# A change to a kernel

A Trainium2 kernel in raw Bass. Each change is traced through the code before it is run; then its result is given, and at the end why.

## The inputs

From the reference program:

~~~python
D_MODEL = 1024
BATCH = 1
SEQ = 256
DEPTH = 1
CHUNK = 64
Q_BLOCK = 128
RET_HEADS = 4
RET_HEAD_DIM = 128
RET_WIDTH = RET_HEADS * RET_HEAD_DIM
FOX_HEADS = 8
FOX_HEAD_DIM = 64
FOX_WIDTH = FOX_HEADS * FOX_HEAD_DIM
MIX_WIDTH = RET_WIDTH + FOX_WIDTH
IN_PROJ_WIDTH = 4 * RET_WIDTH + 3 * FOX_WIDTH + FOX_HEADS
ROPE_BASE = 10000.0
N_EXPERTS = 32
TOP_K = 4
D_FF = D_MODEL
SWIGLU_ALPHA = 1.702
SWIGLU_LIMIT = 7.0
EXPERT_BLOCK = 256
RMS_EPS = 1e-5
GN_EPS = 1e-5
kernel_name = "hybrid_retention_fox_moe_block"
_drawn_inputs = setup_inputs
def setup_inputs(seed: int = 0) -> dict:
    key = jax.random.key(seed)
    ks = jax.random.split(key, 14)
    f32 = jnp.float32
    x = jax.random.normal(ks[0], (BATCH, SEQ, D_MODEL), f32)
    norm_mix_g = 1.0 + 0.02 * jax.random.normal(ks[1], (DEPTH, D_MODEL), f32)
    w_in = jax.random.normal(ks[2], (DEPTH, D_MODEL, IN_PROJ_WIDTH), f32) * D_MODEL ** -0.5
    b_forget = jax.random.uniform(ks[3], (DEPTH, FOX_HEADS), f32, minval=1.0, maxval=6.0)
    w_out = jax.random.normal(ks[4], (DEPTH, MIX_WIDTH, D_MODEL), f32) * MIX_WIDTH ** -0.5
    norm_ffn_g = 1.0 + 0.02 * jax.random.normal(ks[5], (DEPTH, D_MODEL), f32)
    w_router = jax.random.normal(ks[6], (DEPTH, D_MODEL, N_EXPERTS), f32) * D_MODEL ** -0.5
    b_router = 0.01 * jax.random.normal(ks[7], (DEPTH, N_EXPERTS), f32)
    w_exp_in = jax.random.normal(ks[8], (DEPTH, N_EXPERTS, D_MODEL, 2 * D_FF), f32) * D_MODEL ** -0.5
    b_exp_in = 0.01 * jax.random.normal(ks[9], (DEPTH, N_EXPERTS, 2 * D_FF), f32)
    w_exp_out = jax.random.normal(ks[10], (DEPTH, N_EXPERTS, D_FF, D_MODEL), f32) * D_FF ** -0.5
    b_exp_out = 0.01 * jax.random.normal(ks[11], (DEPTH, N_EXPERTS, D_MODEL), f32)
    norm_final_g = 1.0 + 0.02 * jax.random.normal(ks[12], (D_MODEL,), f32)
    return {"x": x, "norm_mix_g": norm_mix_g, "w_in": w_in, "b_forget": b_forget,
            "w_out": w_out, "norm_ffn_g": norm_ffn_g, "w_router": w_router,
            "b_router": b_router, "w_exp_in": w_exp_in, "b_exp_in": b_exp_in,
            "w_exp_out": w_exp_out, "b_exp_out": b_exp_out, "norm_final_g": norm_final_g}
def setup_inputs(seed=0):
    import zlib
    import numpy as np
    out = dict(_drawn_inputs(seed))
    spreads = {}
    factors = {'b_exp_in': 8.0, 'b_exp_out': 8.0, 'norm_final_g': 2.886}
    for name, (base, spread) in spreads.items():
        noise = np.random.default_rng([zlib.crc32(name.encode()), seed]).standard_normal(out[name].shape)
        drawn = base * np.exp(spread * noise) if base else spread * noise
        out[name] = __import__('jax').numpy.asarray(drawn.astype(out[name].dtype))
    for name, factor in factors.items():
        out[name] = (out[name] * factor).astype(out[name].dtype)
    return out
~~~

## The kernel

This version passes the check below. Parts that the changes do not touch are left out, as marked.

~~~python
from contextlib import ExitStack
import numpy as np
import concourse.bass as bass
from concourse import mybir
F32 = mybir.dt.float32
BF16 = mybir.dt.bfloat16
I32 = mybir.dt.int32
U32 = mybir.dt.uint32
ALU = mybir.AluOpType
ACT = mybir.ActivationFunctionType
AX = mybir.AxisListType
P = 128
SEQ, DM = 256, 1024
TT = SEQ // P
KC = DM // P
NW = 512
RET_HEADS, RET_D = 4, 128
FOX_HEADS, FOX_D = 8, 64
CHUNK = 64
EXPERTS, TOP_K = 32, 4
SLOTS = 64
ROUNDS = SEQ // SLOTS
UNPICKED = 1024.0
RMS_EPS = GN_EPS = 1e-5
LIMIT, ALPHA = 7.0, 1.702
# ... lines 26 to 32 stand in the diff
    CONST_AT[_name] = (_n, _w)
    _n += _w
CONST_W = _n
def constant_table():
    t = np.zeros((P, CONST_W), np.float32)
    def put(name, a):
        at, w = CONST_AT[name]
        t[:a.shape[0], at:at + w] = a.reshape(a.shape[0], w)
# ... lines 41 to 54 left out
    for key0, query0, at, n in ((0, 0, 0, SEQ), (P, P, SEQ, P)):
# ... lines 56 to 61 left out
    ids = np.arange(SLOTS)
    none = np.full(SLOTS, 0.5)
    put("slot_ids", np.broadcast_to(np.concatenate([ids, none, none, ids]), (P, 4 * SLOTS)).astype(np.float32))
    put("expert_ids", np.broadcast_to(np.arange(EXPERTS), (P, EXPERTS)).astype(np.float32))
# ... lines 66 to 71 stand in the diff
    + [("fq0", "act"), ("fq1", "act"), ("fz", "dve"), ("fk0", "act"), ("fk1", "act")]
    + [("fqT0", "dve"), ("fqT1", "dve")]
    + [("rq0", "dve"), ("rq1", "dve"), ("fkT0", "act"), ("fkT1", "act")]
# ... lines 75 to 77 left out
    + [("rqT0", "dve"), ("rqT1", "dve"), ("rkT0", "act"), ("rkT1", "act")]
    + [("rv0", "act"), ("rv1", "act")]
    + [(f"pT{g}", "dve" if g % 2 else "act") for g in range(6)]
# ... lines 81 to 92 stand in the diff
          ("fv", 3072, 0), ("rv", 1024, 1), ("rg", 1536, 2)]
FZ_COL = 3584
SLOT_OF = {name: s for name, _, s in CHUNKS}
OUT_ORDER = [4, 5, 6, 7, 0, 1, 2, 3]
ARENA = {
# ... lines 98 to 101 left out
    "rqT": (12288, 1024), "rkT": (13312, 1024),
    "rv": (14336, 1024), "rg": (15360, 1024), "augq": (14336, 1024), "augk": (15360, 1024),
    "eg": (16384, 1024), "on": (17408, 1024),
# ... lines 105 to 114 stand in the diff
RING_W2 = KC * 2 * DM
RING_W = RING_W2 + KC * DM
def build(nc, x, norm_mix_g, w_in, b_forget, w_out, norm_ffn_g, w_router, b_router,
          w_exp_in, b_exp_in, w_exp_out, b_exp_out, norm_final_g, table, out):
    with ExitStack() as ctx:
        def sb(name, shape, dt=F32):
            return ctx.enter_context(nc.sbuf_tensor(name, shape, dt))
        def sem(name):
            return ctx.enter_context(nc.semaphore(name))
        ring = sb("ring", [P, RING_W])
        arena = sb("arena", [P, ARENA_W])
        const = sb("const", [P, CONST_W])
# ... lines 127 to 134 stand in the diff
        causal_h = sb("causal_h", [P, P], BF16)
        b_fox = sb("b_fox", [FOX_HEADS, 1])
        w_rt = sb("w_rt", [P, KC, EXPERTS])
        b_rt = sb("b_rt", [P, EXPERTS])
        ss = sb("ss", [P, 2 * TT])
        negmax = sb("negmax", [P, TT * FOX_HEADS])
        psum_p = sb("psum_p", [P, TT * FOX_HEADS])
        rsum_p = sb("rsum_p", [P, TT * FOX_HEADS])
        stats = sb("stats", [P, RET_HEADS, 6])
        mv = sb("mv", [P, RET_HEADS, 2])
        root_of = sb("root_of", [P, 14])
# ... lines 146 to 151 stand in the diff
        gate4 = sb("gate4", [P, TT, TOP_K])
        gsum = sb("gsum", [P, TT])
        negtop = sb("negtop", [P, TT])
        picked = sb("picked", [P, TT, EXPERTS], BF16)
# ... lines 156 to 158 left out
        most = sb("most", [1, 1], I32)
        sel = sb("sel", [P, TT, SLOTS], BF16)
        sel_row = sb("sel_row", [3 * EXPERTS, SLOTS], BF16)
        psum = ctx.enter_context(nc.psum_tensor("psum", [P, BANKS, NW], F32))
        def area(name, *shape):
            at, w = ARENA[name]
            v = arena[:, at:at + w]
            if len(shape) == 2:
                v = v.rearrange("p (a b) -> p a b", a=shape[0])
            if len(shape) == 3:
                v = v.rearrange("p (a b c) -> p a b c", a=shape[0], b=shape[1])
            return v
        def c(name):
            at, w = CONST_AT[name]
            return const[:, at:at + w]
# ... lines 174 to 180 stand in the diff
        rq, rk, rv, rg, eg, on = (area(n, TT, NW) for n in ("rq", "rk", "rv", "rg", "eg", "on"))
        fqT, fkTe, fkTo = (area(n, 4, SEQ) for n in ("fqT", "fkTe", "fkTo"))
        rqT, rkT = (area(n, RET_HEADS, SEQ) for n in ("rqT", "rkT"))
        rot = area("rot", 2, NW)
        rsc = area("rsc", RET_HEADS, 384)
        augq, augk = (area(n).bitcast(BF16).rearrange("p (h t) -> p h t", h=FOX_HEADS) for n in ("augq", "augk"))
        zwork = area("zwork", 7, SEQ)
        z_parts = area("z_parts").bitcast(BF16)[0:FOX_HEADS, :].rearrange("p (s t) -> p s t", s=6)
        onehot, gated = (area(n).rearrange("p (t j e) -> p t j e", t=TT, j=TOP_K) for n in ("onehot", "gated"))
# ... lines 190 to 196 stand in the diff
        bias, bias_rest = area("bias"), area("bias_rest")
        bias_rows, bias_part = area("bias_rows").bitcast(BF16), area("bias_part").bitcast(BF16)
        xT = area("xT", KC, SLOTS)
        gm, lc, lg, sg, act, y = (area(n) for n in ("gm", "lc", "lg", "sg", "act", "y"))
        actT, cab = area("actT", 4, P), area("cab", 4, P)
        gs = area("gs", TT, 4 * SLOTS)
        result = area("result", TT, DM)
# ... lines 204 to 208 left out
        x_in, const_in, tables_in, gain_in, small_in = ([sem(f"x_in{t}") for t in range(TT)], sem("const_in"),
                                                        sem("tables_in"), sem("gain_in"), sem("small_in"))
        halves_ready = sem("halves_ready")
        chunk_in = {name: sem(f"{name}_in") for name, _, _ in CHUNKS}
        wout_in = [sem(f"wout_in{j}") for j in range(2)]
        bias_in, gains_in, aug_in = sem("bias_in"), sem("gains_in"), sem("aug_in")
        psum_full = sem("psum_full")
        freed = {"act": sem("freed_by_act"), "dve": sem("freed_by_dve")}
        dve_done, act_done = sem("dve_done"), sem("act_done")
        xn_ready, aug_zero, gate_f, neg_f = sem("xn_ready"), sem("aug_zero"), sem("gate_f"), sem("neg_f")
        z_abs, z_ln = sem("z_abs"), sem("z_ln")
# ... lines 220 to 225 stand in the diff
        w1_in = [sem(f"w1_in{k}") for k in range(KC)]
        w2_in = [sem(f"w2_in{k}") for k in range(KC)]
        w1_used, w2_used = sem("w1_used"), sem("w2_used")
        sel_ready, gath_done, xT_ready = sem("sel_ready"), sem("gath_done"), sem("xT_ready")
        row_ready, rows_used = sem("row_ready"), sem("rows_used")
        h_ready, gm_ready, lc_ready, lg_ready, sg_ready, a_ready = (
            sem("h_ready"), sem("gm_ready"), sem("lc_ready"), sem("lg_ready"), sem("sg_ready"), sem("a_ready"))
# ... lines 233 to 239 stand in the diff
        x_dram = x[0].rearrange("(t p) d -> p t d", p=P)
        out_dram = out[0].rearrange("(t p) d -> p t d", p=P)
# ... lines 242 to 259 stand in the diff
        block = ctx.enter_context(nc.Block())
        def rounds(eng, body):
            need = eng.alloc_register(f"need_{eng.engine.name}")
            eng.reg_mov(need, SLOTS)
            with eng.Fori(0, ROUNDS) as r:
                with eng.If(eng.snap(need) > r * SLOTS):
                    body(r)
                    eng.wait_ge(routed, 1)
                    eng.reg_load(need, most[0:1, 0:1])
        @block.sync
        def _(sp):
# ... lines 271 to 273 left out
            for t in range(TT):
                sp.dma_start(acc[:, t, :], x_dram[:, t, :]).then_inc(x_in[t], 16)
# ... lines 276 to 280 left out
            for name, gone in (("fv", "fq1"), ("rv", "fk1"), ("rg", "rq1")):
                sp.wait_ge(psum_full, full(gone))
                load_chunk(name)
            def one_round(r):
                with sp.Fori(0, EXPERTS) as e:
# ... lines 286 to 289 left out
                    for k in range(KC):
                        if k < KC - 1:
                            sp.wait_ge(w2_used, (KC - 1) * i + k + 1)
                        else:
                            sp.wait_ge(psum_full, full("out3"))
                            sp.wait_ge(y_done, i + 1)
                        sp.dma_start(w2[:, k, :], w_exp_out[0, e, k * P:(k + 1) * P, :]).then_inc(w2_in[k], 16)
                for t in range(TT):
                    sp.wait_ge(final_ready, TT * r + t + 1)
                    sp.dma_start(out_dram[:, t, :], result[:, t, :]).then_inc(stored, 16)
# ... lines 300 to 303 left out
        def _(pool):
# ... lines 305 to 316 left out
            pool.wait_ge(psum_full, full("qk5"))
            for s in range(3):
                rows = bias[s * EXPERTS:(s + 1) * EXPERTS, :]
                pool.dma_start(rows[:, 0:2 * DM], b_exp_in[0]).then_inc(bias_in, 16)
                pool.dma_start(rows[:, 2 * DM:3 * DM], b_exp_out[0]).then_inc(bias_in, 16)
            n = 3 * EXPERTS
            pool.wait_ge(bias_in, 16 * 6)
            pool.wait_ge(psum_full, full("rs3"))
            nc.gpsimd.tensor_copy(bias_part[0:n, :], bias[0:n, :]).then_inc(pool_done, 1)
            pool.wait_ge(pool_done, 1)
            nc.gpsimd.tensor_tensor(bias_rest[0:n, :], bias[0:n, :], bias_part[0:n, :], ALU.subtract).then_inc(pool_done, 1)
            pool.wait_ge(psum_full, full("rg1"))
            pool.dma_start(area("g_ffn"), norm_ffn_g[0:1, :].to_broadcast([P, DM])).then_inc(gains_in, 16)
            pool.dma_start(area("g_final"), norm_final_g.rearrange("(a d) -> a d", a=1).to_broadcast([P, DM])) \
                .then_inc(gains_in, 16)
            pool.wait_ge(psum_full, full("pv1"))
# ... lines 333 to 343 stand in the diff
        def _(pe):
            mm = nc.tensor.matmul
            for first in (cT_done, rows_used, y_done):
                pe.sem_inc(first, 1)
            def transposes(name, pieces):
                for j, piece in enumerate(pieces):
                    ins = nc.tensor.transpose(bank(name)[:, j * P:(j + 1) * P], piece, ident)
                ins.then_inc(psum_full, 1)
            def project(name):
                pe.wait_ge(chunk_in[name], 16)
                for t in range(TT):
                    free_bank(pe, f"{name}{t}")
                    for k in range(KC):
                        ins = mm(bank(f"{name}{t}"), uT[:, k, t * P:(t + 1) * P], chunk_ap(name)[:, k, :],
# ... lines 358 to 365 stand in the diff
            pe.wait_ge(freed["act"], drained("uT2"))
            pe.wait_ge(freed["dve"], drained("uT3"))
# ... lines 368 to 371 left out
            ins.then_inc(psum_full, 1)
            project("fk")
            pe.wait_ge(freed["act"], drained("fq1"))
# ... lines 375 to 378 left out
            pe.wait_ge(freed["act"], drained("fk1"))
# ... lines 380 to 383 left out
            pe.wait_ge(freed["dve"], drained("fqT1"))
            pe.wait_ge(freed["act"], drained("fkT1"))
# ... lines 386 to 388 left out
            for g, (t, h0, nh, keys) in enumerate(QK_GROUPS):
# ... lines 390 to 398 left out
                ins.then_inc(psum_full, 1)
# ... lines 400 to 406 left out
            pe.wait_ge(psum_full, full("fv1"))
# ... lines 408 to 414 left out
            pe.wait_ge(freed["dve"], drained("rqT1"))
            pe.wait_ge(freed["act"], drained("rkT1"))
            for h in range(RET_HEADS):
                free_bank(pe, f"rs{h}")
                mm(bank(f"rs{h}")[:, 0:SEQ], rkT[:, h, 0:P], rqT[:, h, :], start=True, stop=True)
                mm(bank(f"rs{h}")[:, SEQ:384], rkT[:, h, P:SEQ], rqT[:, h, P:SEQ], start=True, stop=True) \
                    .then_inc(psum_full, 1)
            pe.wait_ge(psum_full, full("rv1"))
            pe.sem_inc(w1_used, 2)
            project("rg")
            pe.wait_ge(freed["act"], drained("pT4"))
            pe.wait_ge(freed["dve"], drained("pT5"))
            for g in range(2):
# ... lines 428 to 437 left out
                ins.then_inc(psum_full, 1)
            pe.wait_ge(psum_full, full("rg1"))
            pe.sem_inc(w1_used, 4)
            pe.wait_ge(freed["dve"], drained("rs3"))
            pe.wait_ge(freed["act"], drained("rv1"))
            for t in range(TT):
# ... lines 444 to 452 left out
                ins.then_inc(psum_full, 1)
            def out_chunk(j, t):
                for n in range(2):
                    ins = mm(bank(f"out{2 * t + n}"), mixT[:, OUT_ORDER[j], t * P:(t + 1) * P],
                             w2[:, j, n * NW:(n + 1) * NW], start=(j == 0), stop=(j == KC - 1))
                    if j == KC - 1:
                        ins.then_inc(psum_full, 1)
# ... lines 460 to 462 left out
            pe.wait_ge(freed["act"], drained("pv1"))
# ... lines 464 to 467 left out
            for t in range(TT):
                pe.wait_ge(ron_ready, t + 1)
                free_bank(pe, f"rT{t}")
                transposes(f"rT{t}", [on[:, t, h * P:(h + 1) * P] for h in range(RET_HEADS)])
            pe.wait_ge(freed["act"], drained("rT1"))
# ... lines 473 to 495 stand in the diff
            pos = bank("pos")
            mm(pos[:, 0:32], before_h[:, :], picked[:, 0, :], start=True, stop=True)
            mm(pos[:, 32:64], ones_h[:, :], picked[:, 0, :], start=True, stop=False)
            mm(pos[:, 32:64], before_h[:, :], picked[:, 1, :], start=False, stop=True)
            mm(pos[:, 64:96], ones_h[:, :], picked[:, 0, :], start=True, stop=False)
            mm(pos[:, 64:96], ones_h[:, :], picked[:, 1, :], start=False, stop=True).then_inc(psum_full, 1)
# ... lines 502 to 510 left out
            def combine(t):
                for half in range(2):
                    ins = mm(psum[:, CB + half, :], cab[:, 2 * half + t, :], y, start=True, stop=True)
                ins.then_inc(comb_done, 1)
            def one_round(r):
                g0 = r * (EXPERTS + 1)
# ... lines 517 to 523 stand in the diff
                    pe.wait_ge(xT_ready, g + 1)
                    pe.wait_ge(lc_ready, i + 1)
                    for k in range(KC):
# ... lines 527 to 573 left out
                pe.wait_ge(y_ready, (r + 1) * EXPERTS + 1)
                pe.wait_ge(cab_ready, (r + 1) * EXPERTS + r + 1)
                pe.wait_ge(comb_added, 2 * (g0 + EXPERTS) + 1)
# ... lines 577 to 587 stand in the diff
                eng.dma_start(b_fox[:, :], b_forget[0].rearrange("(p a) -> p a", a=1)).then_inc(small_in, 16)
            eng.dma_start(w_rt[:, :, :], w_router[0].rearrange("(k p) e -> p k e", p=P)).then_inc(small_in, 16)
            eng.dma_start(b_rt[:, :], b_router[0:1, :].to_broadcast([P, EXPERTS])).then_inc(small_in, 16)
            eng.dma_start(const[:, 4 * P:], table[:, 4 * P:]).then_inc(tables_in, 16)
            act_i = nc.scalar.activation
            def copy(o, i, scale=1.0):
                return act_i(o, i, ACT.Copy, scale=scale)
            eng.wait_ge(x_in[0], 16)
            act_i(xn[:, 0, :], acc[:, 0, :], ACT.Square, accum_out=ss[:, 0:1]).then_inc(sq_done, 1)
            def square_roots(event):
                cols = ROOT_COLS[event]
                eng.wait_ge(root_ready, event + 1)
                act_i(root_sqrt[:, cols], root_of[:, cols], ACT.Sqrt).then_inc(seed_ready, 1)
            square_roots(0)
            def scaled_uT(name, g):
# ... lines 603 to 609 stand in the diff
                copy(o, i, scale).then_inc(freed["act"], 1)
# ... lines 611 to 617 stand in the diff
            for t in range(TT):
                read(f"fq{t}", fq[:, t, :], bank(f"fq{t}"), scale=FOX_D ** -0.5)
            z_neg, z_exp, z_log = zwork[0:FOX_HEADS, 1, :], zwork[0:FOX_HEADS, 2, :], zwork[0:FOX_HEADS, 3, :]
            eng.wait_ge(z_abs, 1)
            act_i(z_exp, z_neg, ACT.Exp).then_inc(act_done, 1)
            eng.wait_ge(act_done, 1)
            act_i(z_log, z_exp, ACT.Ln, bias=1.0).then_inc(z_ln, 1)
            for t in range(TT):
                read(f"fk{t}", fk[:, t, :], bank(f"fk{t}"))
            for t in range(TT):
                eng.wait_ge(psum_full, full(f"fkT{t}"))
                cols = slice(t * P, (t + 1) * P)
                copy(fkTe[0:FOX_D, :, cols], four(f"fkT{t}")[0:FOX_D, :, :])
                copy(fkTo[FOX_D:P, :, cols], four(f"fkT{t}")[FOX_D:P, :, :]).then_inc(freed["act"], 1)
            for g, (t, h0, nh, keys) in enumerate(QK_GROUPS):
# ... lines 633 to 638 left out
                ins.then_inc(freed["act"], 1)
# ... lines 640 to 651 left out
            for t in range(TT):
                eng.wait_ge(psum_full, full(f"rg{t}"))
                act_i(eg[:, t, :], bank(f"rg{t}"), ACT.Exp, scale=-1.0)
                copy(rg[:, t, :], bank(f"rg{t}")).then_inc(freed["act"], 1)
            for g in range(2):
                read(f"pv{g}", mixT[:, 4 + 2 * g:6 + 2 * g, :], bank(f"pv{g}").rearrange("p (j t) -> p j t", j=2))
            for t in range(TT):
# ... lines 659 to 672 stand in the diff
                      accum_out=gsum[:, t:t + 1]).then_inc(gexp_ready, 1)
            def read_xT():
                copy(xT[:, :, :], psum[:, XT, :].rearrange("p (k s) -> p k s", k=KC)).then_inc(xT_ready, 1)
            def one_round(r):
# ... lines 677 to 679 left out
                with eng.Fori(0, EXPERTS) as e:
# ... lines 681 to 683 left out
                    act_i(sg, gm, ACT.Sigmoid, scale=ALPHA).then_inc(sg_ready, 1)
# ... lines 685 to 687 left out
                    copy(actT[:, :, :], psum[:, AT, :].rearrange("p (j q) -> p j q", j=4)).then_inc(actT_ready, 1)
                    eng.wait_ge(cT_done, i + 2)
                    eng.wait_ge(comb_done, 2 * g + 2)
                    copy(cab[:, :, :], psum[:, CT, :].rearrange("p (j q) -> p j q", j=4)).then_inc(cab_ready, 1)
                    eng.wait_ge(y_done, i + 2)
                    copy(y, psum[:, Y, :]).then_inc(y_ready, 1)
                eng.wait_ge(comb_added, 2 * (g0 + EXPERTS) + 2)
                act_i(result[:, 0, :], acc[:, 0, :], ACT.Square, accum_out=ss[:, 0:1]).then_inc(final_sq, 1)
                eng.wait_ge(final_w, r + 1)
                act_i(root_sqrt[:, ROOT_COLS[5]], root_of[:, ROOT_COLS[5]], ACT.Sqrt).then_inc(final_seed, 1)
            rounds(eng, one_round)
        @block.vector
        def _(dve):
# ... lines 701 to 704 left out
            def then(ins):
                steps[0] += 1
                ins.then_inc(dve_done, 1)
                dve.wait_ge(dve_done, steps[0])
            def inverse_roots(event, square, scale, eps):
# ... lines 710 to 713 left out
                v.tensor_scalar(w, square, scale, eps, ALU.mult, ALU.add).then_inc(root_ready, 1)
# ... lines 715 to 725 left out
            dve.wait_ge(sq_done, 1)
            inverse_roots(0, ss[:, 0:TT], 1.0 / DM, RMS_EPS)
            for t in range(TT):
                v.tensor_scalar(xn[:, t, :], acc[:, t, :], inv_root[:, t:t + 1], None, ALU.mult).then_inc(xn_ready, 1)
            dve.wait_ge(freed["act"], drained("gT"))
            for name, g in (("uT1", 1), ("uT3", 3)):
# ... lines 732 to 742 stand in the diff
            v.scalar_tensor_tensor(out=zneg, in0=zb, scalar=-1.0, in1=zb, op0=ALU.mult, op1=ALU.min).then_inc(z_abs, 1)
            dve.wait_ge(z_ln, 1)
            then(v.scalar_tensor_tensor(out=zls, in0=zb, scalar=0.0, in1=zlog, op0=ALU.min, op1=ALU.subtract))
# ... lines 746 to 751 left out
            v.tensor_tensor(z_parts[:, 2, :], znf, z_parts[:, 1, :], ALU.subtract).then_inc(gate_f, 1)
            dve.wait_ge(gate_f, 1)
            v.tensor_scalar(z_parts[:, 3:6, :], z_parts[:, 0:3, :], -1.0, None, ALU.mult).then_inc(neg_f, 1)
            def four(name):
                return bank(name).rearrange("p (j t) -> p j t", j=4)
            def read(name, o, i):
                dve.wait_ge(psum_full, full(name))
                v.tensor_copy(o, i).then_inc(freed["dve"], 1)
            for t in range(TT):
                read(f"fqT{t}", fqT[:, :, t * P:(t + 1) * P], four(f"fqT{t}"))
            def rotate(name, dst, t):
                dve.wait_ge(psum_full, full(name))
                src = bank(name).rearrange("p (h a j) -> p h a j", h=RET_HEADS, a=2)
                part = rot[:, 0, :].rearrange("p (h a j) -> p h a j", h=RET_HEADS, a=2)
# ... lines 766 to 770 left out
                v.tensor_tensor(turn[:, :, 1, :], src[:, :, 0, :], sin[:, t:t + 1, :].to_broadcast(shape), ALU.mult) \
                    .then_inc(freed["dve"], 1)
                dve.wait_ge(freed["dve"], drained(name))
                then(v.tensor_tensor(dst[:, t, :], rot[:, 0, :], rot[:, 1, :], ALU.add))
            dve.wait_ge(tables_in, 16)
# ... lines 776 to 779 left out
            for g, (t, h0, nh, keys) in enumerate(QK_GROUPS):
                dve.wait_ge(psum_full, full(f"qk{g}"))
                col = t * FOX_HEADS + h0
                v.tensor_reduce(negmax[:, col:col + nh], bank(f"qk{g}").rearrange("p (h s) -> p h s", h=nh),
                                AX.X, ALU.max, negate=True).then_inc(max_ready, 1)
            for g, (t, h0, nh, keys) in enumerate(QK_GROUPS):
                dve.wait_ge(freed["act"], drained(f"qk{g}"))
# ... lines 787 to 790 left out
                scale = rsum_p[:, col:col + nh].rearrange("p (h a) -> p h a", a=1).to_broadcast([P, nh, keys])
                v.tensor_tensor(tile, tile, scale, ALU.mult).then_inc(p_norm, 1)
# ... lines 793 to 798 left out
            for h in range(RET_HEADS):
                dve.wait_ge(psum_full, full(f"rs{h}"))
                v.tensor_tensor(rsc[:, h, :], bank(f"rs{h}")[:, 0:384], decay[:, h, :], ALU.mult) \
                    .then_inc(freed["dve"], 1)
            dve.wait_ge(freed["act"], drained("rg1"))
# ... lines 804 to 806 left out
            for t in range(TT):
                dve.wait_ge(psum_full, full(f"ro{t}"))
# ... lines 809 to 816 left out
                for h in range(RET_HEADS):
                    ins = v.tensor_scalar(on[:, t, h * P:(h + 1) * P], tile[:, h, :], mv[:, h, 0:1],
                                          inv_root[:, ROOT_COLS[1 + t].start + h:ROOT_COLS[1 + t].start + h + 1], ALU.subtract, ALU.mult)
# ... lines 820 to 826 stand in the diff
                    dve.wait_ge(psum_full, full(f"out{g}"))
                    cols = slice(n * NW, (n + 1) * NW)
# ... lines 829 to 849 stand in the diff
                shape = [P, TOP_K, EXPERTS]
                then(v.tensor_tensor(onehot[:, t, :, :], expert_ids.rearrange("p (a e) -> p a e", a=1).to_broadcast(shape),
                                     top_i[:, t, 0:TOP_K].rearrange("p (j a) -> p j a", a=1).to_broadcast(shape),
                                     ALU.is_equal))
                v.tensor_reduce(picked[:, t, :], onehot[:, t, :, :].rearrange("p j e -> p e j"), AX.X, ALU.max) \
                    .then_inc(picked_ready, 1)
# ... lines 856 to 880 stand in the diff
                for t in range(TT):
                    then(v.tensor_scalar(gate4[:, t, :], gate4[:, t, :], gsum[:, t:t + 1], None, ALU.mult))
                    then(v.tensor_tensor(gated[:, t, :, :], onehot[:, t, :, :],
                                         gate4[:, t, :].rearrange("p (j a) -> p j a", a=1).to_broadcast(shape), ALU.mult))
                    then(v.tensor_reduce(gates[:, t, :], gated[:, t, :, :].rearrange("p j e -> p e j"), AX.X, ALU.add))
# ... lines 886 to 889 left out
            def add_combined(t):
                v.tensor_tensor(acc[:, t, :], acc[:, t, :], psum[:, CB:CB + 2, :].rearrange("p b n -> p (b n)"),
                                ALU.add).then_inc(comb_added, 1)
            def one_round(r):
                g0 = r * (EXPERTS + 1)
                with dve.If(r > 0):
                    v.tensor_scalar(slot_of[:, :, :], slot_of[:, :, :], float(SLOTS), None, ALU.subtract).then_inc(moved, 1)
# ... lines 897 to 899 left out
                with dve.Fori(0, EXPERTS) as e:
# ... lines 901 to 910 left out
                    v.tensor_scalar(sel_row[:, :], ones[0:3 * EXPERTS, 0:SLOTS], piece_row[0:3 * EXPERTS, bass.ds(e, 1)],
                                    None, ALU.mult).then_inc(row_ready, 1)
                    dve.wait_ge(h_ready, i + 1)
                    v.tensor_scalar(gm, psum[:, H0, :], LIMIT, None, ALU.min).then_inc(gm_ready, 1)
                    v.tensor_scalar(lc, psum[:, H1, :], LIMIT, -LIMIT, ALU.min, ALU.max).then_inc(lc_ready, 1)
# ... lines 916 to 920 left out
                    v.tensor_tensor(act, lg, sg, ALU.mult).then_inc(a_ready, 1)
# ... lines 922 to 930 left out
                v.tensor_tensor_reduce(result[:, 1, :], acc[:, 1, :], acc[:, 1, :], 1.0, 0.0,
                                       ALU.mult, ALU.add, ss[:, 1:2]).then_inc(final_step, 1)
                dve.wait_ge(final_step, 6 * r + 1)
                dve.wait_ge(final_sq, r + 1)
                v.tensor_scalar(w, ss[:, 0:TT], 1.0 / DM, RMS_EPS, ALU.mult, ALU.add).then_inc(final_w, 1)
# ... lines 936 to 938 left out
                v.tensor_tensor(t_, root, root, ALU.mult).then_inc(final_step, 1)
                dve.wait_ge(final_step, 6 * r + 3)
                v.tensor_tensor(t_, t_, w, ALU.mult).then_inc(final_step, 1)
                dve.wait_ge(final_step, 6 * r + 4)
                v.tensor_scalar(t_, t_, -0.5, 1.5, ALU.mult, ALU.add).then_inc(final_step, 1)
                dve.wait_ge(final_step, 6 * r + 5)
                v.tensor_tensor(root, root, t_, ALU.mult).then_inc(final_step, 1)
                dve.wait_ge(final_step, 6 * r + 6)
                for t in range(TT):
                    col = cols.start + t
# ... lines 949 to 955 stand in the diff
        "w_exp_in", "b_exp_in", "w_exp_out", "b_exp_out", "norm_final_g"]
def kernel(**inputs):
# ... lines 958 to 971 left out
~~~

## The check

Each version is built for the chip and then run in the instruction-level simulator with its race detector on. The run must end, and the outputs must be finite and agree with the reference within bounds. A version can fail by a data race, a semaphore race, a deadlock, NaN or inf, wrong values, a read of memory that it has not written, or a refusal by the build. The simulator fills memory that was never written with NaN and refuses most reads of bytes that still belong to an earlier tile.

## Change 1, to the kernel above

~~~diff
--- before.py
+++ after.py
@@ -26,7 +26,8 @@
 MASKED = -1e30
 CONST_COLS = [("ident", P), ("before", P), ("ones", P), ("causal", P), ("cos", TT * 64),
               ("sin", TT * 64), ("negsin", TT * 64), ("decay", RET_HEADS * 384),
-              ("slot_ids", 4 * SLOTS), ("expert_ids", EXPERTS), ("piece_row", EXPERTS + 2)]
+              ("slot_ids", 4 * SLOTS), ("expert_ids", EXPERTS), ("piece_row", EXPERTS + 2),
+              ("stack", EXPERTS)]
 CONST_AT = {}
 _n = 0
 for _name, _w in CONST_COLS:
@@ -66,6 +67,7 @@
     rows = np.zeros((P, EXPERTS + 2), np.float32)
     rows[:3 * EXPERTS, :EXPERTS] = np.tile(np.eye(EXPERTS), (3, 1))
     put("piece_row", rows)
+    put("stack", np.tile(np.eye(EXPERTS), (P // EXPERTS, 1)).astype(np.float32))
     return t
 GROUPS = (
     [("gT", "act"), ("uT0", "act"), ("uT1", "dve"), ("uT2", "act"), ("uT3", "dve")]
@@ -81,12 +83,17 @@
     + [(f"rs{h}", "dve") for h in range(RET_HEADS)]
     + [("rg0", "act"), ("rg1", "act"), ("pv0", "act"), ("pv1", "act")]
     + [("ro0", "dve"), ("ro1", "dve"), ("rT0", "act"), ("rT1", "act")]
-    + [(f"out{g}", "dve") for g in range(4)]
-    + [("vT00", "act"), ("vT01", "act"), ("logits0", "dve")]
-    + [("vT10", "act"), ("vT11", "dve"), ("logits1", "dve"), ("pos", "dve")]
+    + [("out0", "dve"), ("out1", "dve"), ("hT00", "act"), ("hT01", "act"), ("part0", "act")]
+    + [("out2", "dve"), ("out3", "dve"), ("logits0", "dve")]
+    + [("hT10", "act"), ("hT11", "dve"), ("part1", "act"), ("logits1", "dve"), ("pos", "dve")]
 )
 GROUP_AT = {name: n for n, (name, _) in enumerate(GROUPS)}
 BANKS = 8
+BANK_OF = {name: n % BANKS for name, n in GROUP_AT.items()}
+_b = BANK_OF["ro0"]
+BANK_OF.update({name: (_b + step) % BANKS for name, step in (
+    ("out0", 4), ("out1", 5), ("out2", 6), ("out3", 7), ("hT00", 0), ("hT01", 1), ("part0", 2), ("logits0", 3),
+    ("hT10", 0), ("hT11", 1), ("part1", 2), ("logits1", 4), ("pos", 6))})
 QK_GROUPS = [(0, 0, 4, P), (0, 4, 4, P)] + [(1, 2 * j, 2, SEQ) for j in range(4)]
 PT_GROUPS = [(0, 0, 0), (0, 0, 4), (1, 0, 0), (1, 0, 4), (1, 1, 0), (1, 1, 4)]
 CHUNKS = [("fq", 2048, 0), ("fk", 2560, 1), ("rq", 0, 2), ("rk", 512, 3),
@@ -105,10 +112,10 @@
     "rot": (18432, 1024), "rsc": (18432, 1536),
     "g_ffn": (0, 1024), "g_final": (1024, 1024),
     "bias": (8192, 3072), "bias_rest": (2048, 3072), "bias_rows": (11264, 1536), "bias_part": (12800, 1536),
-    "u": (5120, 2048), "u_rest": (2048, 2048), "u_parts": (16384, 3072), "vT": (14336, 2048),
+    "u": (5120, 2048), "u_rest": (9216, 2048), "u_parts": (16384, 3072), "hT": (14336, 2048),
     "xT": (8192, 512), "gm": (8704, 512), "lc": (9216, 512), "lg": (9728, 512), "sg": (10240, 512),
     "act": (10752, 512), "actT": (4096, 512), "cab": (4608, 512), "gs": (7168, 512), "y": (7680, 512),
-    "onehot": (12800, 256), "gated": (13056, 256), "result": (5120, 2048),
+    "onehot": (19456, 256), "gated": (19712, 256), "result": (5120, 2048),
 }
 ARENA_W = 19968
 ROOT_COLS = [slice(0, 2), slice(2, 6), slice(6, 10), slice(10, 11), slice(11, 12), slice(12, 14)]
@@ -127,8 +134,8 @@
         acc = sb("acc", [P, TT, DM])
         mixT = sb("mixT", [P, KC, SEQ])
         w_z = sb("w_z", [P, KC, FOX_HEADS])
-        g_rows = sb("g_rows", [KC, P])
-        g_mix = sb("g_mix", [P, KC])
+        g_rows = sb("g_rows", [2 * KC, P])
+        g_cols = sb("g_cols", [P, 2 * KC])
         ident_h = sb("ident_h", [P, P], BF16)
         before_h = sb("before_h", [P, P], BF16)
         ones_h = sb("ones_h", [P, P], BF16)
@@ -146,6 +153,7 @@
         inv_root = sb("inv_root", [P, 14])
         root_t = sb("root_t", [P, 14])
         root_sqrt = sb("root_sqrt", [P, 14])
+        partial = sb("partial", [P, TT, P])
         logits = sb("logits", [P, TT, EXPERTS])
         top_v = sb("top_v", [P, TT, 8])
         top_i = sb("top_i", [P, TT, 8], U32)
@@ -174,7 +182,7 @@
         ident, before, ones, causal = c("ident"), c("before"), c("ones"), c("causal")
         cos, sin, negsin = (c(n).rearrange("p (t j) -> p t j", t=TT) for n in ("cos", "sin", "negsin"))
         decay = c("decay").rearrange("p (h j) -> p h j", h=RET_HEADS)
-        slot_ids, expert_ids, piece_row = c("slot_ids"), c("expert_ids"), c("piece_row")
+        slot_ids, expert_ids, piece_row, stack = c("slot_ids"), c("expert_ids"), c("piece_row"), c("stack")
         uT = area("uT", KC, SEQ)
         xn = area("xn", TT, DM)
         fq, fk, fv = (area(n, TT, NW) for n in ("fq", "fk", "fv"))
@@ -190,7 +198,7 @@
         p_w, pT_w = area("p"), area("pT")
         pT0 = pT_w[:, 0:2048].rearrange("p (h t) -> p h t", h=FOX_HEADS)
         pT1 = pT_w[:, 2048:3072].rearrange("p (h t) -> p h t", h=FOX_HEADS)
-        vT = area("vT", KC, SEQ)
+        hT = area("hT", KC, SEQ)
         u = area("u", TT, DM)
         u_rest = area("u_rest", TT, DM)
         u_parts = area("u_parts").bitcast(BF16).rearrange("p (s t d) -> p s t d", s=3, t=TT)
@@ -220,6 +228,7 @@
         max_ready, p_ready, p_norm = sem("max_ready"), sem("p_ready"), sem("p_norm")
         fkz = sem("fkz")
         ron_ready, h_done, sq_done = sem("ron_ready"), sem("h_done"), sem("sq_done")
+        rest_ready, parts_ready, split_done = sem("rest_ready"), sem("parts_ready"), sem("split_done")
         u_ready, rows_ready, pool_done = sem("u_ready"), sem("rows_ready"), sem("pool_done")
         topv_ready, gexp_ready, picked_ready, routed = (
             sem("topv_ready"), sem("gexp_ready"), sem("picked_ready"), sem("routed"))
@@ -233,7 +242,9 @@
         aT_done, actT_ready, gs_ready, cT_done, cab_ready = (
             sem("aT_done"), sem("actT_ready"), sem("gs_ready"), sem("cT_done"), sem("cab_ready"))
         y_done, y_ready, comb_done, comb_added = sem("y_done"), sem("y_ready"), sem("comb_done"), sem("comb_added")
+        w_rt_ready = sem("w_rt_ready")
         root_ready, seed_ready = sem("root_ready"), sem("seed_ready")
+        row_moved = sem("row_moved")
         moved, stored, round_stored = sem("moved"), sem("stored"), sem("round_stored")
         final_sq, final_w, final_seed, final_step, final_ready = (
             sem("final_sq"), sem("final_w"), sem("final_seed"), sem("final_step"), sem("final_ready"))
@@ -242,18 +253,18 @@
         w_in_dram = w_in[0].rearrange("(k p) n -> p k n", p=P)
         w_out_dram = w_out[0].rearrange("(k p) n -> p k n", p=P)
         def bank(name):
-            return psum[:, GROUP_AT[name] % BANKS, :]
+            return psum[:, BANK_OF[name], :]
         def drained(name):
             n = GROUP_AT[name]
             return sum(1 for _, e in GROUPS[:n + 1] if e == GROUPS[n][1])
         def full(name):
             return GROUP_AT[name] + 1
         def free_bank(eng, name):
-            n = GROUP_AT[name] - BANKS
-            if n >= 0:
-                before_name, reader = GROUPS[n]
-                eng.wait_ge(freed[reader], drained(before_name))
-        Y = GROUP_AT["pos"] % BANKS
+            for before_name, reader in reversed(GROUPS[:GROUP_AT[name]]):
+                if BANK_OF[before_name] == BANK_OF[name]:
+                    eng.wait_ge(freed[reader], drained(before_name))
+                    break
+        Y = BANK_OF["pos"]
         H0, CB = [b for b in range(0, BANKS, 2) if Y not in (b, b + 1)][:2]
         H1 = H0 + 1
         XT, CT, AT = [b for b in range(BANKS) if b not in (Y, H0, H1, CB, CB + 1)]
@@ -333,11 +344,11 @@
             pool.wait_ge(pool_done, 2)
             nc.gpsimd.memset(y, 0.0).then_inc(pool_done, 1)
             pool.wait_ge(pool_done, 3)
-            nc.gpsimd.tensor_copy(bias_rows[0:EXPERTS, :], bias_part[0:EXPERTS, :]).then_inc(pool_done, 1)
+            pool.dma_start(bias_rows[0:EXPERTS, :], bias_part[0:EXPERTS, :]).then_inc(row_moved, 16)
+            pool.wait_ge(row_moved, 16)
+            nc.gpsimd.tensor_copy(bias_part[0:n, :], bias_rest[0:n, :]).then_inc(pool_done, 1)
             pool.wait_ge(pool_done, 4)
-            nc.gpsimd.tensor_copy(bias_part[0:n, :], bias_rest[0:n, :]).then_inc(pool_done, 1)
-            pool.wait_ge(pool_done, 5)
-            nc.gpsimd.tensor_copy(bias_rows[EXPERTS:2 * EXPERTS, :], bias_part[EXPERTS:2 * EXPERTS, :]).then_inc(rows_ready, 1)
+            pool.dma_start(bias_rows[EXPERTS:2 * EXPERTS, :], bias_part[EXPERTS:2 * EXPERTS, :]).then_inc(row_moved, 16)
             nc.gpsimd.tensor_tensor(bias_rows[2 * EXPERTS:n, :], bias_rest[2 * EXPERTS:n, :],
                                     bias_part[2 * EXPERTS:n, :], ALU.subtract).then_inc(rows_ready, 1)
         @block.tensor
@@ -358,8 +369,8 @@
                                  start=(k == 0), stop=(k == KC - 1))
                     ins.then_inc(psum_full, 1)
             pe.wait_ge(const_in, 16)
-            pe.wait_ge(gain_in, 16)
-            nc.tensor.transpose(bank("gT")[:, 0:KC], g_rows[:, :], ident[0:KC, 0:KC]).then_inc(psum_full, 1)
+            pe.wait_ge(gain_in, 32)
+            nc.tensor.transpose(bank("gT")[:, 0:2 * KC], g_rows[:, :], ident[0:2 * KC, 0:2 * KC]).then_inc(psum_full, 1)
             pe.wait_ge(xn_ready, TT)
             for g in range(4):
                 transposes(f"uT{g}", [xn[:, t, k * P:(k + 1) * P] for k in (2 * g, 2 * g + 1) for t in range(TT)])
@@ -473,23 +484,39 @@
             pe.wait_ge(wout_in[1], 16)
             for j in range(4, KC):
                 out_chunk(j, 0)
+            def turn_h(t):
+                pe.wait_ge(h_done, t + 1)
+                for g in range(2):
+                    free_bank(pe, f"hT{t}{g}")
+                    transposes(f"hT{t}{g}", [acc[:, t, k * P:(k + 1) * P] for k in range(4 * g, 4 * g + 4)])
+            def part_logits(t):
+                free_bank(pe, f"part{t}")
+                for k in range(KC):
+                    if k % 4 == 0:
+                        name = f"hT{t}{k // 4}"
+                        pe.wait_ge(freed[GROUPS[GROUP_AT[name]][1]], drained(name))
+                    at = (k % 4) * EXPERTS
+                    ins = mm(bank(f"part{t}")[at:at + EXPERTS, 0:P], w_rt[:, k, :], hT[:, k, t * P:(t + 1) * P],
+                             start=(k < 4), stop=(k >= 4), tile_position=(0, at))
+                ins.then_inc(psum_full, 1)
+            def sum_logits(t):
+                pe.wait_ge(freed["act"], drained(f"part{t}"))
+                free_bank(pe, f"logits{t}")
+                mm(bank(f"logits{t}")[:, 0:EXPERTS], partial[:, t, :], stack, start=True, stop=True).then_inc(psum_full, 1)
+            pe.wait_ge(w_rt_ready, 1)
+            pe.wait_ge(tables_in, 16)
             for j in range(4, KC):
                 ins = out_chunk(j, 1)
                 if j < KC - 1:
                     ins.then_inc(w2_used, 1)
-            for t in range(TT):
-                pe.wait_ge(u_ready, t + 1)
-                for g in range(2):
-                    free_bank(pe, f"vT{t}{g}")
-                    transposes(f"vT{t}{g}", [u[:, t, k * P:(k + 1) * P] for k in range(4 * g, 4 * g + 4)])
-                free_bank(pe, f"logits{t}")
-                for k in range(KC):
-                    if k % 4 == 0:
-                        name = f"vT{t}{k // 4}"
-                        pe.wait_ge(freed[GROUPS[GROUP_AT[name]][1]], drained(name))
-                    ins = mm(bank(f"logits{t}")[:, 0:EXPERTS], vT[:, k, t * P:(t + 1) * P],
-                             w_rt[:, k, :], start=(k == 0), stop=(k == KC - 1))
-                ins.then_inc(psum_full, 1)
+                if j == KC - 3:
+                    turn_h(0)
+                if j == KC - 2:
+                    part_logits(0)
+            sum_logits(0)
+            turn_h(1)
+            part_logits(1)
+            sum_logits(1)
             pe.wait_ge(halves_ready, 4)
             pe.wait_ge(picked_ready, 2)
             free_bank(pe, "pos")
@@ -517,7 +544,8 @@
                 pe.wait_ge(sel_ready, g0 + 1)
                 gather()
                 pe.wait_ge(routed, 1)
-                pe.wait_ge(rows_ready, 2)
+                pe.wait_ge(rows_ready, 1)
+                pe.wait_ge(row_moved, 32)
                 with pe.Fori(0, EXPERTS) as e:
                     i = r * EXPERTS + e
                     g = r * (EXPERTS + 1) + e
@@ -577,11 +605,14 @@
                 combine(0)
                 pe.wait_ge(comb_added, 2 * (g0 + EXPERTS) + 2)
                 combine(1)
+            pe.wait_ge(parts_ready, 3)
+            pe.wait_ge(split_done, TT)
             rounds(pe, one_round)
         @block.scalar
         def _(eng):
             eng.sem_inc(y_ready, 1)
-            eng.dma_start(g_rows[:, :], norm_mix_g[0].rearrange("(k p) -> k p", p=P)).then_inc(gain_in, 16)
+            for j, gain in enumerate((norm_mix_g, norm_ffn_g)):
+                eng.dma_start(g_rows[j * KC:(j + 1) * KC, :], gain[0].rearrange("(k p) -> k p", p=P)).then_inc(gain_in, 16)
             eng.dma_start(const[:, 0:4 * P], table[:, 0:4 * P]).then_inc(const_in, 16)
             eng.dma_start(w_z[:, :, :], w_in_dram[:, :, FZ_COL:FZ_COL + FOX_HEADS]).then_inc(small_in, 16)
             with nc.allow_non_contiguous_dma(reason="eight words"):
@@ -603,7 +634,7 @@
                 eng.wait_ge(psum_full, full(name))
                 for j in range(2):
                     k = 2 * g + j
-                    ins = copy(uT[:, k, :], bank(name)[:, j * SEQ:(j + 1) * SEQ], scale=g_mix[:, k:k + 1])
+                    ins = copy(uT[:, k, :], bank(name)[:, j * SEQ:(j + 1) * SEQ], scale=g_cols[:, k:k + 1])
                 ins.then_inc(freed["act"], 1)
             def read(name, o, i, scale=1.0):
                 eng.wait_ge(psum_full, full(name))
@@ -611,7 +642,7 @@
             def four(name):
                 return bank(name).rearrange("p (j t) -> p j t", j=4)
             eng.wait_ge(psum_full, full("gT"))
-            copy(g_mix[:, :], bank("gT")[:, 0:KC]).then_inc(freed["act"], 1)
+            copy(g_cols[:, :], bank("gT")[:, 0:2 * KC]).then_inc(freed["act"], 1)
             eng.wait_ge(freed["act"], drained("gT"))
             scaled_uT("uT0", 0)
             scaled_uT("uT2", 2)
@@ -659,14 +690,29 @@
                 square_roots(1 + t)
             for t in range(TT):
                 read(f"rT{t}", mixT[:, 0:RET_HEADS, t * P:(t + 1) * P], four(f"rT{t}"))
-            for t in range(TT):
+            def square_h(t):
                 eng.wait_ge(h_done, t + 1)
-                act_i(area("u", TT, DM)[:, t, :], acc[:, t, :], ACT.Square,
-                      accum_out=ss[:, TT + t:TT + t + 1]).then_inc(sq_done, 1)
-                square_roots(3 + t)
-            for name in ("vT00", "vT01", "vT10"):
+                act_i(u[:, t, :], acc[:, t, :], ACT.Square, accum_out=ss[:, TT + t:TT + t + 1]).then_inc(sq_done, 1)
+            def read_hT(name):
                 t, g = int(name[2]), int(name[3])
-                read(name, vT[:, 4 * g:4 * g + 4, t * P:(t + 1) * P], four(name))
+                read(name, hT[:, 4 * g:4 * g + 4, t * P:(t + 1) * P], four(name))
+            def read_part(t):
+                read(f"part{t}", partial[:, t, :], bank(f"part{t}")[:, 0:P])
+            square_h(0)
+            square_roots(3)
+            read_hT("hT00")
+            read_hT("hT01")
+            eng.wait_ge(rest_ready, 1)
+            copy(u_parts[:, 1, 0, :], u_rest[:, 0, :]).then_inc(parts_ready, 1)
+            read_part(0)
+            square_h(1)
+            read_hT("hT10")
+            square_roots(4)
+            read_part(1)
+            eng.wait_ge(u_ready, TT)
+            copy(u_parts[:, 0, 1, :], u[:, 1, :]).then_inc(parts_ready, 1)
+            eng.wait_ge(rest_ready, 2)
+            copy(u_parts[:, 1, 1, :], u_rest[:, 1, :]).then_inc(parts_ready, 1)
             for t in range(TT):
                 eng.wait_ge(topv_ready, t + 1)
                 act_i(gate4[:, t, :], top_v[:, t, 0:TOP_K], ACT.Exp, bias=negtop[:, t:t + 1],
@@ -732,11 +778,14 @@
                 dve.wait_ge(psum_full, full(name))
                 for j in range(2):
                     k = 2 * g + j
-                    ins = v.tensor_scalar(uT[:, k, :], bank(name)[:, j * SEQ:(j + 1) * SEQ], g_mix[:, k:k + 1],
+                    ins = v.tensor_scalar(uT[:, k, :], bank(name)[:, j * SEQ:(j + 1) * SEQ], g_cols[:, k:k + 1],
                                           None, ALU.mult)
                 ins.then_inc(freed["dve"], 1)
             zb, zneg, zlog, zls, zf, znf = (zwork[0:FOX_HEADS, j, :] for j in (0, 1, 3, 4, 5, 6))
             dve.wait_ge(small_in, 16 * 4)
+            v.tensor_tensor(w_rt[:, :, :], w_rt[:, :, :],
+                            g_cols[:, KC:2 * KC].rearrange("p (k a) -> p k a", a=1).to_broadcast([P, KC, EXPERTS]),
+                            ALU.mult).then_inc(w_rt_ready, 1)
             dve.wait_ge(psum_full, full("fz"))
             v.tensor_scalar(zb, bank("fz")[0:FOX_HEADS, 0:SEQ], b_fox[:, 0:1], None, ALU.add).then_inc(freed["dve"], 1)
             dve.wait_ge(freed["dve"], drained("fz"))
@@ -820,7 +869,6 @@
                 ins.then_inc(freed["dve"], 1)
                 dve.wait_ge(freed["dve"], drained(f"ro{t}"))
                 v.tensor_tensor(on[:, t, :], on[:, t, :], rg[:, t, :], ALU.mult).then_inc(ron_ready, 1)
-            uf, rest = area("u", TT, DM), area("u_rest", TT, DM)
             def add_mix(t):
                 for n in range(2):
                     g = 2 * t + n
@@ -829,21 +877,25 @@
                     v.tensor_tensor(acc[:, t, cols], acc[:, t, cols], bank(f"out{g}"), ALU.add).then_inc(freed["dve"], 1)
                 dve.wait_ge(freed["dve"], drained(f"out{2 * t + 1}"))
                 dve.sem_inc(h_done, 1)
-            def norm_h(t):
+            def h_roots(t):
                 dve.wait_ge(sq_done, 2 + t)
                 inverse_roots(3 + t, ss[:, TT + t:TT + t + 1], 1.0 / DM, RMS_EPS)
+            def norm_h(t):
                 v.scalar_tensor_tensor(out=u[:, t, :], in0=acc[:, t, :], scalar=inv_root[:, ROOT_COLS[3 + t]],
                                        in1=area("g_ffn"), op0=ALU.mult, op1=ALU.mult).then_inc(u_ready, 1)
                 dve.wait_ge(u_ready, t + 1)
-            def split_u(t, n):
-                left = uf[:, t, :] if n == 0 else rest[:, t, :]
-                then(v.tensor_copy(u_parts[:, n, t, :], left))
-                out_ = rest[:, t, :] if n == 0 else u_parts[:, 2, t, :]
-                then(v.tensor_tensor(out_, left, u_parts[:, n, t, :], ALU.subtract))
+            def u_less_part0(t):
+                v.tensor_tensor(u_rest[:, t, :], u[:, t, :], u_parts[:, 0, t, :], ALU.subtract).then_inc(rest_ready, 1)
+                dve.wait_ge(rest_ready, t + 1)
+            def last_part(t):
+                v.tensor_tensor(u_parts[:, 2, t, :], u_rest[:, t, :], u_parts[:, 1, t, :], ALU.subtract) \
+                    .then_inc(split_done, 1)
             def pick(t):
                 name = f"logits{t}"
                 dve.wait_ge(psum_full, full(name))
-                v.tensor_tensor(logits[:, t, :], bank(name)[:, 0:EXPERTS], b_rt[:, :], ALU.add).then_inc(freed["dve"], 1)
+                v.scalar_tensor_tensor(out=logits[:, t, :], in0=bank(name)[:, 0:EXPERTS],
+                                       scalar=inv_root[:, ROOT_COLS[3 + t]], in1=b_rt[:, :],
+                                       op0=ALU.mult, op1=ALU.add).then_inc(freed["dve"], 1)
                 dve.wait_ge(freed["dve"], drained(name))
                 then(v.max(top_v[:, t, :], logits[:, t, :]))
                 then(v.max_index(top_i[:, t, :], top_v[:, t, :], logits[:, t, :]))
@@ -856,25 +908,24 @@
                 v.tensor_scalar(negtop[:, t:t + 1], top_v[:, t, 0:1], -1.0, None, ALU.mult).then_inc(topv_ready, 1)
             dve.wait_ge(gains_in, 32)
             add_mix(0)
+            h_roots(0)
             norm_h(0)
-            dve.wait_ge(rows_ready, 2)
-            split_u(0, 0)
+            then(v.tensor_copy(u_parts[:, 0, 0, :], u[:, 0, :]))
+            dve.wait_ge(pool_done, 2)
+            u_less_part0(0)
             add_mix(1)
-            split_u(0, 1)
+            pick(0)
+            read("hT11", hT[:, 4:8, P:SEQ], four("hT11"))
+            h_roots(1)
+            pick(1)
             norm_h(1)
-            split_u(1, 0)
-            pick(0)
-            read("vT11", vT[:, 4:8, P:SEQ], four("vT11"))
-            split_u(1, 1)
-            pick(1)
             dve.wait_ge(picked_ready, TT)
             then(v.tensor_scalar(unpicked[:, :, :], picked[:, :, :], UNPICKED, UNPICKED, ALU.mult, ALU.subtract))
             dve.wait_ge(psum_full, full("pos"))
             pos = bank("pos")
             then(v.tensor_tensor(slot_of[:, :, 0:EXPERTS], pos[:, 0:64].rearrange("p (t e) -> p t e", t=TT),
                                  unpicked[:, :, :], ALU.add))
-            def count_and_gates():
-                v.tensor_reduce(most[0:1, 0:1], pos[0:1, 64:96], AX.X, ALU.max).then_inc(routed, 1)
+            def gates_by_expert():
                 dve.wait_ge(gexp_ready, TT)
                 then(v.reciprocal(gsum[:, :], gsum[:, :]))
                 shape = [P, TOP_K, EXPERTS]
@@ -949,7 +1000,13 @@
                     v.scalar_tensor_tensor(out=result[:, t, :], in0=acc[:, t, :], scalar=inv_root[:, col:col + 1],
                                            in1=area("g_final"), op0=ALU.mult, op1=ALU.mult).then_inc(final_ready, 1)
             select(0)
-            count_and_gates()
+            v.tensor_reduce(most[0:1, 0:1], pos[0:1, 64:96], AX.X, ALU.max).then_inc(routed, 1)
+            dve.wait_ge(parts_ready, 2)
+            u_less_part0(1)
+            last_part(0)
+            dve.wait_ge(parts_ready, 3)
+            last_part(1)
+            gates_by_expert()
             rounds(dve, one_round)
 DVE_ROTATED = 16
 _INS = ["x", "norm_mix_g", "w_in", "b_forget", "w_out", "norm_ffn_g", "w_router", "b_router",
~~~

### Trace

1. The diff, in order.
 - Constants: `stack` adds 32 columns.
 - GROUPS: the tail becomes out0, out1, hT00, hT01, part0, out2, out3, logits0, hT10, hT11, part1, logits1, pos; `BANK_OF` overrides banks.
 - ARENA: `u_rest` moves 2048→9216, `vT` becomes `hT`, `onehot`/`gated` move to 19456/19712.
 - SBUF: `g_rows` 16 rows, `g_cols`, `partial` (1 KiB). New semaphores.
 - `free_bank` searches back by bank.
 - Pool: two row copies become DMAs on `row_moved`; `rows_ready` ends at 1.
 - PE: gT takes 16 rows; `turn_h`, `part_logits`, `sum_logits`; new waits before rounds.
 - ACT: second gain DMA, squares, hT and part reads, three split copies.
 - DVE: `w_rt` scaled, `h_roots`, split reordered, `rows_ready` wait replaced by `pool_done` 2.

2. Space, in bytes per partition. ring 98304, arena 79872, const 2786×4 = 11144, acc and mixT 8192 each: 205704. The printed small tensors before `picked` and including it bring 210860. `most`, `sel`, `sel_row` add 388: 211248. Three declarations are left out (slot_of, unpicked and gates by their uses, about 800): about 212050, against about 208 KiB. It fits narrowly if those lines are what their uses suggest.

3. Banks. With b = bank of ro0, the overrides give out0..out3 b+4..b+7, as consecutive numbering gave. hT00 takes b, last held by ro0 (DVE); hT01 b+1 (ro1); part0 b+2 (rT0); logits0 b+3 (rT1). hT10, hT11 and part1 follow hT00, hT01 and part0; logits1 follows out0; pos b+6 follows out2. Old pos stood 14 groups after ro0, also b+6, so Y and the round banks stay. `reversed(GROUPS[:...])` finds each of those holders.

4. Does drain order match GROUPS? ACT drains rT0, rT1, hT00, hT01, part0, hT10, part1. DVE drains out0, out1, out2, out3, logits0, hT11, logits1. Both match. PE fills: out0/out1 at j=7 of t=0, hT00/hT01 after j=5 of t=1, part0 after j=6, out2/out3 at j=7, then logits0. This matches `full`.

5. Could the new waits form a cycle? PE's `turn_h(0)` needs h_done 1, from out0/out1, already full. ACT before `read_part(0)` waits rest_ready 1, which needs DVE `pool_done` 2, reached by pool after rs3. DVE `pick(0)` needs logits0, which needs part0 read. ACT `square_roots(4)` needs root_ready 5 from `h_roots(1)`, which needs sq_done 3 from the earlier `square_h(1)` and follows the hT11 read. `part_logits(1)` needs that read, not `pick(1)`. ACT's last copies need u_ready 2 and rest_ready 2; DVE reaches the latter after parts_ready 2. No cycle in the printed lines.

6. Logits arithmetic. `part_logits` writes [32,128] at partitions 0, 32, 64, 96 with `tile_position=(0, at)`. k=0..3 start and k=4..7 accumulate on the same four quadrants. The Trainium skill's PSUM page makes the zero region bank × quadrants, so a start in one quadrant leaves the others' bits. Position equals output start, as required. `sum_logits` contracts 128 rows with four stacked identities, adding the four partial sums. Gain is folded in w_rt (`g_cols[:, KC+k]`, matching `(k p)`), and inv_root multiplies before the bias. The value is the reference's, up to rounding.

7. New names. `w_rt` is scaled after small_in 64 and after freed gT; PE waits w_rt_ready. `stack` arrives under tables_in, which PE waits for. `partial` is read after drained part. gain_in 32 covers both gain DMAs.

8. Split parts. [0,0] is DVE with `then`; [1,0], [0,1], [1,1] are ACT, parts_ready 1, 2, 3; [2,0], [2,1] are DVE, split_done 2. PE waits 3 and 2 before rounds. `u_less_part0(1)` follows parts_ready 2; `last_part(1)` follows 3. ACT's [1,0] lands on `on`, already transposed since ACT read rT1. These close.

9. Moved arena. u_rest 9216..11264 lies over `bias`, whose last readers are the pool copy and subtract: `pool_done` 2 closes it. onehot at 19456 is past u_parts' end (19456) and over the dead tail of rsc; DVE waited for ro. hT 14336 is past bias_part's end and over dead rv/rg.

10. Pool chain: bias_part is written at pool_done 1, rows 0:32 moved, row_moved 16 waited, then bias_part rewritten; pool_done is 4. The second DMA and the subtract only read bias_part. PE waits rows_ready 1 and row_moved 32. The pieces are right.

11. What went with the removed `dve.wait_ge(rows_ready, 2)`? It ordered every later DVE write, and through sel_ready and the rest ACT's too, behind pool's last read of bias_rest. bias_rest is 2048..5120, read by `tensor_copy(bias_part, bias_rest)` and by the final subtract. actT is 4096..4608 and cab 4608..5120: both inside it. Now DVE knows only pool_done 2, before those two reads.

12. actT is written in ACT's loop after PE work that follows `pe.wait_ge(rows_ready, 1)`: ordered. The in-loop cab copy waits `comb_done, 2 * g + 2` and is ordered likewise.

13. Is cab written earlier? PE's end wait is `cab_ready, (r + 1) * EXPERTS + r + 1`: 33 in round 0, 66 in round 1. ACT's loop gives 32 per round, so one more per round comes from outside the printed loop. `comb_added` also counts 33 combines per round, and the loop's cab copy waits for trip 0's combine, so that first combine uses a cab made beforehand. In round 1 y still holds the last expert's result, so cab must then be neutral. The lines are left out (ACT 677 to 679 or DVE 897 to 899 are candidates); pool has no round body. A pre-loop write by ACT or DVE in round 0 precedes any work gated by PE's rows_ready wait.

14. Would anything printed order it? DVE's chain is pool_done 2, parts_ready 3, picked_ready, pos and gexp_ready; ACT's is rest_ready, u_ready and topv_ready. None includes pool_done 4 or rows_ready. Pool's later memset, two DMA steps and wide copies may still be running. So that write would meet pool's reads of bias_rest columns 2560..3072 unordered.

15. Weighing. Banks, counts, split and logits close. The exposed place is cab over bias_rest, opened by dropping the rows_ready wait; the writer itself is unprinted and is inferred from the count of 33. The narrow space sum and the tiled fp32 matmul are lesser risks. The forecast is a data race on cab against pool's reads of bias_rest, held with moderate confidence.

Verdict before the run: it fails with a data race (chance of passing: 42 in 100).

### Result

The version failed with a data race.

~~~text
RaceCondition: Single-core race (core 0)
WRITE(arena) without proper synchronization with prior op READ(arena) which is Pool instruction #30, but this WRITE is only synchronized with Pool instructions through #25.
Prior Instruction I-283 :  PL TensorCopy wait:S[row_moved]>=16 out=[dt.bfloat16@arena_set+25600:[[39936, 96], [1, 3072]]] in=[dt.float32@arena_set+2048:[[19968, 96], [1, 3072]]]  update:S[pool_done]++1
Current Instruction I-1570 : DVE Memset out=[dt.float32@arena_set+4608:[[19968, 128], [1, 512]]] mode=Const constant=0  update:S[cab_ready]++1
~~~

## Trying a fix

Steps 11, 13 and 14 found this fault. The current instruction, I-1570, is the DVE memset of cab at 4608. The prior one, I-283, is Pool #30, which reads bias_rest at 2048 to 5120. DVE is ordered only through Pool #25. A repair must order the memset behind that read and the final subtract's.

~~~diff
--- before.py
+++ after.py
@@ -1007,4 +1007,5 @@
             dve.wait_ge(parts_ready, 3)
             last_part(1)
+            dve.wait_ge(rows_ready, 1)
             gates_by_expert()
             rounds(dve, one_round)
~~~

The subtract that raises rows_ready follows Pool's wait for pool_done 4, so one count covers both reads of bias_rest. The memset likely stands in DVE's round body, behind the new wait. Pool's remaining chain waits for nothing that DVE makes later, so no cycle appears. The count is exactly one. actT is ordered through PE already. What remains is a fault hidden later in the rounds, or wrong values from the tiled router product. Chance of passing: 83 in 100.

The patched version passed the check.

The run confirms that the one wait orders both of Pool's reads before the preset and that no second fault shows in the simulator; the patched version was not run on a chip. It cures the fault. Placed before `gates_by_expert()`, it gives up the overlap of that work with Pool's tail, although the printed lines there touch none of `bias_rest`. The place of the preset in the round body was a guess at left-out lines.

## Why change 1 failed

The rule comes from the Trainium skill's architecture overview: engines run independently, and unsynchronized access to one memory is a real hazard. Before the change, the dropped wait for Pool's last step, meant for the old place of `u_rest`, guarded these columns too. A chip is exposed: were the preset first, the lower bias pieces of 512 `b_exp_out` columns would be wrong. Whether its timing meets that is not run.

The trace in hindsight. Steps 11, 13 and 14 decided it and hold: the removed wait, the preset that the count of 33 per round implies, and the lack of any printed order. Recounted: 2786 constant columns, 205704, 210860 and 211248 bytes, bank b+6 for `pos`, 33 and 66 for `cab_ready`, `bias_rest` columns 2560 to 3072; all stand.

Step 13 inferred the write from counts and left its engine open between ACT and DVE; the message settles it as DVE. The exact line stays unprinted. Step 2 guessed about 800 bytes for three unprinted declarations; the version reached simulation, so the space fits. The patched version passed, which settles the tiled matmul in the simulator only.

To carry over. When a change moves a buffer and drops or weakens the wait that guarded its old place, list every other tile over the columns whose readers that wait covered and find what now orders its first write behind the old readers, the preset outside the loop included.
